# A change to a kernel

A Trainium2 kernel in raw Bass. Each change is traced through the code before it is run; then its result is given, and at the end why.

## The inputs

From the reference program:

~~~python
D_MODEL = 1024
BATCH = 1
SEQ = 512
DEPTH = 1
CHUNK = 64
D_MIX = D_MODEL
D_CONV = D_MIX // 2
D_GMLP = D_MIX - D_CONV
CONV_WIDTH = 31
GMLP_HEADS = 8
GMLP_HEAD_DIM = D_GMLP // GMLP_HEADS
GMLP_BLOCK = 128
N_EXPERTS = 32
TOP_K = 4
D_FF = D_MODEL
SWIGLU_ALPHA = 1.702
SWIGLU_LIMIT = 7.0
EXPERT_BLOCK = 256
EPS = 1e-5
kernel_name = "hybrid_conv_gmlp_moe_block"
_drawn_inputs = setup_inputs
def setup_inputs(seed: int = 0) -> dict:
    key = jax.random.key(seed)
    ks = jax.random.split(key, 24)
    f32 = jnp.float32
    nrm = lambda k, shape, s: jax.random.normal(k, shape, f32) * s
    L = DEPTH
    return {
        "x": nrm(ks[0], (BATCH, SEQ, D_MODEL), 1.0),
        "norm1_g": 1.0 + nrm(ks[1], (L, D_MODEL), 0.02),
        "w_in": nrm(ks[2], (L, D_MODEL, 2 * D_CONV + 2 * D_GMLP), D_MODEL ** -0.5),
        "b_in": nrm(ks[3], (L, 2 * D_CONV + 2 * D_GMLP), 0.02),
        "conv_w": nrm(ks[4], (L, CONV_WIDTH, D_CONV), CONV_WIDTH ** -0.5),
        "conv_b": nrm(ks[5], (L, D_CONV), 0.02),
        "conv_ln_g": 1.0 + nrm(ks[6], (L, D_CONV), 0.02),
        "conv_ln_b": nrm(ks[7], (L, D_CONV), 0.02),
        "sg_ln_g": 1.0 + nrm(ks[8], (L, D_GMLP), 0.02),
        "sg_ln_b": nrm(ks[9], (L, D_GMLP), 0.02),
        "sg_w": nrm(ks[10], (L, GMLP_HEADS, GMLP_BLOCK, GMLP_BLOCK), GMLP_BLOCK ** -0.5),
        "sg_b": 1.0 + nrm(ks[11], (L, GMLP_HEADS, GMLP_BLOCK), 0.1),
        "grp_g_conv": 1.0 + nrm(ks[12], (L, D_CONV), 0.02),
        "grp_g_sg": 1.0 + nrm(ks[13], (L, D_GMLP), 0.02),
        "w_out": nrm(ks[14], (L, D_MIX, D_MODEL), D_MIX ** -0.5),
        "b_out": nrm(ks[15], (L, D_MODEL), 0.02),
        "norm2_g": 1.0 + nrm(ks[16], (L, D_MODEL), 0.02),
        "w_router": nrm(ks[17], (L, D_MODEL, N_EXPERTS), D_MODEL ** -0.5),
        "b_router": nrm(ks[18], (L, N_EXPERTS), 0.01),
        "w_exp1": nrm(ks[19], (L, N_EXPERTS, D_MODEL, 2 * D_FF), D_MODEL ** -0.5),
        "b_exp1": nrm(ks[20], (L, N_EXPERTS, 2 * D_FF), 0.02),
        "w_exp2": nrm(ks[21], (L, N_EXPERTS, D_FF, D_MODEL), D_FF ** -0.5),
        "b_exp2": nrm(ks[22], (L, N_EXPERTS, D_MODEL), 0.02),
        "final_g": 1.0 + nrm(ks[23], (D_MODEL,), 0.02),
    }
def setup_inputs(seed=0):
    import zlib
    import numpy as np
    out = dict(_drawn_inputs(seed))
    spreads = {}
    factors = {'sg_ln_g': 9.952,
     'sg_ln_b': 8.276,
     'b_exp1': 6.826,
     'b_exp2': 7.837,
     'final_g': 8.454,
     'b_router': 2.913}
    for name, (base, spread) in spreads.items():
        noise = np.random.default_rng([zlib.crc32(name.encode()), seed]).standard_normal(out[name].shape)
        drawn = base * np.exp(spread * noise) if base else spread * noise
        out[name] = __import__('jax').numpy.asarray(drawn.astype(out[name].dtype))
    for name, factor in factors.items():
        out[name] = (out[name] * factor).astype(out[name].dtype)
    return out
~~~

## The kernel

This version passes the check below. Parts that the changes do not touch are left out, as marked.

~~~python
import concourse.bass as bass
from concourse import mybir
from contextlib import ExitStack
F32 = mybir.dt.float32
BF16 = mybir.dt.bfloat16
I32 = mybir.dt.int32
U32 = mybir.dt.uint32
ALU = mybir.AluOpType
ACT = mybir.ActivationFunctionType
AX = mybir.AxisListType
P = 128
SEQ, D = 512, 1024
TT = SEQ // P
KD = D // P
DC = D // 2
CT = DC // P
WIDTH = 31
HEADS, HD = 8, 64
E, TOPK = 32, 4
FF = D
SLOTS = 64
ITEMS = SEQ * TOPK // SLOTS + E
COLS = ITEMS + 1
HALF = D // 2
PAD_ROW = 2 * SEQ
ROWS = PAD_ROW + P
EPS = 1e-5
ALPHA, LIMIT = 1.702, 7.0
R_BV, R_BU = 0, 512
R_CG, R_CB, R_SG, R_SB = 1024, 1536, 2048, 2560
R_GC, R_GS = 3072, 3584
R_BO, R_G2, R_BR = 4096, 5120, 6144
R_N = R_BR + E
Q_G1, Q_BA, Q_BG, Q_CB, Q_CW = 0, 8, 12, 16, 20
Q_SB = Q_CW + CT * WIDTH
Q_N = Q_SB + HEADS
# ... lines 37 to 39 left out
C_TOK = C_T3I + 96
C_HP, C_CP = C_TOK + TT, C_TOK + TT + 1
C_N = C_CP + 1
# ... lines 43 to 60 left out
def build(nc, x_d, w_in_d, w_out_d, w_r_d, w1_d, w2_d, sgw_d, ebias_d, rows_d, fin_g_d, parts_d,
          const_d, ident_d, out_d):
    h2_d = nc.dram_tensor("h2_rows", (ROWS, HALF), F32, kind="Internal").ap()
    acc_d = nc.dram_tensor("acc_rows", (ROWS, HALF), F32, kind="Internal").ap()
    ctx = ExitStack()
    with ctx:
        def sb(name, shape, dt):
            return ctx.enter_context(nc.sbuf_tensor(name, shape, dt))
        def sem(name):
            return ctx.enter_context(nc.semaphore(name))
        w1_slot = [sb("w1_even", [P, KD * 2 * FF], F32), sb("w1_odd", [P, KD * 2 * FF], F32)]
        w2_slot = sb("w2_slot", [P, KD * D], F32)
        XR = sb("XR", [P, TT * D], F32)
        RW = sb("RW", [P, R_N], F32)
# ... lines 75 to 77 left out
        sel1 = sb("sel1", [96, SLOTS], BF16)
        sel2 = sb("sel2", [96, SLOTS], BF16)
        idx_g = sb("idx_g", [P, 1], I32)
        idx_s = sb("idx_s", [P, 1], I32)
        PS = ctx.enter_context(nc.psum_tensor("PS", [P, 8 * 512], F32))
        def bank(b, n=1):
            return PS[:, b * 512:(b + n) * 512]
# ... lines 85 to 90 left out
        S = w1_slot[1]
# ... lines 92 to 99 left out
        PADW = SEQ + WIDTH - 1
# ... lines 101 to 108 left out
        def rt(n, rows=P):
            a = S[0:rows, ro[0]:ro[0] + n]
            ro[0] += n
            return a
# ... lines 113 to 120 left out
        gate = rt(TT * TOPK).rearrange("p (t e) -> p t e", t=TT)
        hot = rt(TT * TOPK * E).rearrange("p (t k e) -> p t k e", t=TT, k=TOPK)
        mask = rt(TT * E).rearrange("p (t e) -> p t e", t=TT)
        base = rt(E)
        place = rt(TT * E).rearrange("p (t e) -> p t e", t=TT)
        picked = rt(TT * TOPK * E).rearrange("p (t k e) -> p t k e", t=TT, k=TOPK)
        dest = rt(16)
        dest_i = rt(16).bitcast(I32)
        slot_i = rt(16).bitcast(I32)
        item_i = rt(16).bitcast(I32)
        slot_f = rt(16)
        item_f = rt(16)
        n_raw = rt(P, E).bitcast(I32)
        n_sh = rt(P, E).bitcast(I32)
        n_it = rt(P, E)
        ended = rt(COLS, E)
        lim = rt(2, 96)
        began = rt(COLS, 96)
        idx_f = rt(ITEMS)
        o += 4096
        assert ro[0] <= o
        sgwT = S[:, o:o + 1024].rearrange("p (h t) -> p h t", h=HEADS)
        con = S[:, o:o + C_N]
        o += 1024
        prm = S[:, o:o + Q_N]
        o += Q_N
        w_r = S[:, o:o + KD * E].rearrange("p (k e) -> p k e", k=KD)
        o += KD * E
        bn = S[:, o:o + 8 * 6].rearrange("p (t n) -> p t n", t=8)
        o += 48
        ag = S[:, o:o + 16].rearrange("p (t n) -> p t n", t=8)
        o += 16
        assert o <= KD * 2 * FF
        x = XR[:, :].rearrange("p (t n) -> p t n", t=TT)
        ssq1, rst1, ssqc, rstc, ssqs, rsts, ssq2, rst2 = (stat[:, 4 * j:4 * j + 4] for j in range(8))
        rlc, rls, ssqf, rstf = (stat[:, 32 + 4 * j:36 + 4 * j] for j in range(4))
        mean_t = stat[:, 48:52]
        nhalf = stat[:, 56:60]
        gathered, xT, g_s, sig_s, l_s, a_s, aT, y_s = (XR[:, 512 * j:512 * j + 512] for j in range(8))
        idx_all = RW[:, 0:COLS].bitcast(I32)
        gate_all = RW[:, 72:72 + COLS]
        sel_all = RW[0:96, 144:144 + 36].bitcast(BF16)
        item_e = RW[:, 184:184 + COLS].bitcast(I32)
        last_item = RW[:, 256:256 + E].bitcast(I32)
        fin_g = RW[:, R_G2:R_G2 + D]
        fin_x = w1_slot[0][:, 0:TT * D].rearrange("p (t n) -> p t n", t=TT)
        fin_o = w1_slot[0][:, TT * D:2 * TT * D].rearrange("p (t n) -> p t n", t=TT)
        x_loaded = [sem(f"x_loaded{t}") for t in range(TT)]
        win_loaded = [sem(f"win_loaded{q}") for q in range(4)]
        rows_loaded, small_loaded, sgw_loaded = sem("rows_loaded"), sem("small_loaded"), sem("sgw_loaded")
        eb_loaded, wout_loaded, con_loaded = sem("eb_loaded"), sem("wout_loaded"), sem("con_loaded")
        wr_loaded, fin_loaded = sem("wr_loaded"), sem("fin_loaded")
        w1_loaded = [[sem(f"w1_loaded{s}_{k}") for k in range(KD)] for s in range(2)]
        w2_loaded = [sem(f"w2_loaded{q}") for q in range(4)]
        pads_stored, h2_stored, acc_stored = sem("pads_stored"), sem("h2_stored"), sem("acc_stored")
        out_stored = sem("out_stored")
        nhalf_set, zero_set, sgw_masked, eb_split = sem("nhalf_set"), sem("zero_set"), sem("sgw_masked"), sem("eb_split")
        x_sumsq, x_rstd, x_normed, xb_ready = sem("x_sumsq"), sem("x_rstd"), sem("x_normed"), sem("xb_ready")
        ht_psum, ht_v, ht_a = sem("ht_psum"), sem("ht_v"), sem("ht_a")
        gate_psum, value_psum, gate_sig, glu_done = sem("gate_psum"), sem("value_psum"), sem("gate_sig"), sem("glu_done")
        tap_done, conv_done = sem("tap_done"), sem("conv_done")
        v_psum, v_biased, v_gelu, v_stats, v_rstd, v_std, v_ready = (sem(n) for n in (
            "v_psum", "v_biased", "v_gelu", "v_stats", "v_rstd", "v_std", "v_ready"))
        u_psum, u_biased, u_gelu = sem("u_psum"), sem("u_biased"), sem("u_gelu")
        c_psum, c_stats, c_rstd, c_std, c_ln, c_silu, c_sumsq, c_scale, c_normed, cT_psum, cT_ready = (
            sem(n) for n in ("c_psum", "c_stats", "c_rstd", "c_std", "c_ln", "c_silu", "c_sumsq",
                             "c_scale", "c_normed", "cT_psum", "cT_ready"))
        mix_psum, mix_done, s_sumsq, s_scale, s_normed, sT_psum, sT_ready = (sem(n) for n in (
            "mix_psum", "mix_done", "s_sumsq", "s_scale", "s_normed", "sT_psum", "sT_ready"))
        o_psum, x2_ready, x2_sumsq, x2_rstd, h2_ready, h2T_psum, h2T_ready, lg_psum = (sem(n) for n in (
            "o_psum", "x2_ready", "x2_sumsq", "x2_rstd", "h2_ready", "h2T_psum", "h2T_ready", "lg_psum"))
        top_ready, ex_ready, hot_ready = sem("top_ready"), sem("ex_ready"), sem("hot_ready")
        rank_psum, count_psum, n_ready, base_psum, ended_ready, e_psum = (sem(n) for n in (
            "rank_psum", "count_psum", "n_ready", "base_psum", "ended_ready", "e_psum"))
        slots_ready, slots_used, table_psum, tables_ready = (sem(n) for n in (
            "slots_ready", "slots_used", "table_psum", "tables_ready"))
        dve_step, pool_step = sem("dve_step"), sem("pool_step")
        dma_go = sem("dma_go")
        idx_set, gathered_in, x_turned, xT_ready, sel1_set, sel2_set = (sem(n) for n in (
            "idx_set", "gathered_in", "x_turned", "xT_ready", "sel1_set", "sel2_set"))
        w1_used, w2_used, mm1_done, mm2_done = sem("w1_used"), sem("w2_used"), sem("mm1_done"), sem("mm2_done")
        g_ready, l_ready, lg_ready, sig_ready, a_ready = (sem(n) for n in (
            "g_ready", "l_ready", "lg_ready", "sig_ready", "a_ready"))
        a_turned, aT_ready, y_ready, idx_s_set, y_added = (sem(n) for n in (
            "a_turned", "aT_ready", "y_ready", "idx_s_set", "y_added"))
        f_loaded = [sem(f"f_loaded{t}") for t in range(TT)]
        f_sumsq, f_rstd, f_ready = sem("f_sumsq"), sem("f_rstd"), sem("f_ready")
        block = ctx.enter_context(nc.Block())
        HC = KD // 2
        def turned(a, kk):
            h, c = kk // HC, kk % HC
            return a[:, c * P + h * SLOTS:c * P + h * SLOTS + SLOTS]
        @block.sync
        def _(sp):
            for t in range(TT):
                sp.dma_start(x[:, t, :], x_d[t * P:(t + 1) * P, :]).then_inc(x_loaded[t], 16)
            wv = w_in_d.rearrange("(k p) n -> p k n", p=P)
            def piece(q, *spans):
                for lo, hi in spans:
                    sp.dma_start(w_in[:, :, lo:hi], wv[:, :, lo:hi]).then_inc(win_loaded[q], 16)
            piece(0, (DC, DC + 256), (0, 256))
            piece(1, (DC + 256, 2 * DC), (256, DC))
            sp.dma_start(RW[:, :], rows_d.partition_broadcast(P)).then_inc(rows_loaded, 16)
            piece(2, (3 * DC, 4 * DC))
            piece(3, (2 * DC, 3 * DC))
            sp.wait_ge(zero_set, 1)
            sp.dma_start(h2_d[PAD_ROW:ROWS, :], zero_rows).then_inc(pads_stored, 16)
            sp.dma_start(acc_d[PAD_ROW:ROWS, :], zero_rows).then_inc(pads_stored, 16)
            sp.wait_ge(eb_split, 1)
            sp.wait_ge(pads_stored, 32)
            sp.dma_start(w_out[:, :, :], w_out_d.rearrange("(k p) n -> p k n", p=P)).then_inc(wout_loaded, 16)
            w1v = w1_d.rearrange("e (k p) n -> e k p n", p=P)
            w2v = w2_d.rearrange("e (q k p) n -> e q p k n", p=P, k=2)
            def load_w1(e, kk, s):
                sp.dma_start(w1_slot[s][:, kk * 2 * FF:(kk + 1) * 2 * FF], w1v[e, kk]).then_inc(w1_loaded[s][kk], 16)
            def load_w2(e, q):
                sp.dma_start(w2_slot[:, q * 2 * D:(q + 1) * 2 * D].rearrange("p (k n) -> p k n", k=2),
                             w2v[e, q]).then_inc(w2_loaded[q], 16)
# ... lines 239 to 260 left out
            def refill(e, s):
                last = sp.value_load(last_item[0:1, bass.ds(e - 2, 1)], min_val=0, max_val=ITEMS - 1)
                for kk in range(KD):
                    sp.wait_ge(w1_used, last * KD + (kk + 1))
                    load_w1(e, kk, s)
                for q in range(4):
                    sp.wait_ge(w2_used, last * 4 + (q + 1))
                    load_w2(e - 1, q)
            with sp.Fori(1, E // 2) as pair:
                refill(2 * pair, 0)
                refill(2 * pair + 1, 1)
            last = sp.value_load(last_item[0:1, E - 2:E - 1], min_val=0, max_val=ITEMS - 1)
            for q in range(4):
                sp.wait_ge(w2_used, last * 4 + (q + 1))
                load_w2(E - 1, q)
            end = sp.value_load(last_item[0:1, E - 1:E], min_val=E - 1, max_val=ITEMS - 1)
            sp.wait_ge(y_added, end * 16 + 16)
            for t in range(TT):
                sp.dma_start(fin_x[:, t, :],
# ... lines 280 to 286 left out
        def _(pool):
            g = nc.gpsimd
            steps = [0]
            def step(ins):
                steps[0] += 1
                ins.then_inc(pool_step, 1)
                pool.wait_ge(pool_step, steps[0])
            def rstd(out, ssq, n):
                step(g.tensor_scalar(out, ssq, 1.0 / n, EPS, ALU.mult, ALU.add))
                return g.tensor_tensor(out, out, nhalf[:, 0:1], ALU.pow)
# ... lines 297 to 314 left out
            pool.wait_ge(rows_loaded, 16)
            pool.wait_ge(x_normed, TT)
            pool.wait_ge(eb_split, 1)
            for t in range(TT):
                g.tensor_tensor(x[:, t, :], x[:, t, :], RW[:, R_BO:R_BO + D], ALU.add).then_inc(xb_ready, 1)
            for t in range(TT):
                for stats, j, rl, done in ((c_stats, 4 + t, rlc, c_rstd), (v_stats, t, rls, v_rstd)):
                    pool.wait_ge(stats, t + 1)
                    step(g.tensor_scalar(rl[:, t:t + 1], ag[:, j, 1:2], 1.0, EPS, ALU.mult, ALU.add))
                    g.tensor_tensor(rl[:, t:t + 1], rl[:, t:t + 1], nhalf[:, 0:1], ALU.pow).then_inc(done, 1)
            for t in range(TT):
                for std, a, rg, rb, done in ((c_std, tc, R_CG, R_CB, c_ln), (v_std, vg, R_SG, R_SB, v_ready)):
                    pool.wait_ge(std, t + 1)
                    step(g.tensor_tensor(a[:, t, :], a[:, t, :], RW[:, rg:rg + DC], ALU.mult))
                    g.tensor_tensor(a[:, t, :], a[:, t, :], RW[:, rb:rb + DC], ALU.add).then_inc(done, 1)
            for t in range(TT):
                pool.wait_ge(c_sumsq, t + 1)
                rstd(rstc[:, t:t + 1], ssqc[:, t:t + 1], DC).then_inc(c_scale, 1)
            for t in range(TT):
                pool.wait_ge(s_sumsq, t + 1)
                rstd(rsts[:, t:t + 1], ssqs[:, t:t + 1], DC).then_inc(s_scale, 1)
            for t in range(TT):
                pool.wait_ge(x2_sumsq, t + 1)
                rstd(rst2[:, t:t + 1], ssq2[:, t:t + 1], D).then_inc(x2_rstd, 1)
            pool.wait_ge(tables_ready, 1)
            pool.wait_ge(h2_stored, 16 * TT)
            pool.wait_ge(acc_stored, 16 * TT)
            pool.wait_ge(pads_stored, 32)
            end = pool.value_load(last_item[0:1, E - 1:E], min_val=E - 1, max_val=ITEMS - 1)
            def gather(j):
                g.tensor_copy(idx_g[:, :], idx_all[:, bass.ds(j, 1)]).then_inc(idx_set, 1)
                pool.wait_ge(idx_set, j + 1)
                pool.sem_inc(dma_go, 1)
                g.indirect_dma_start(gathered, None, h2_d, bass.IndirectOffsetOnAxis(idx_g[:, :].bitcast(U32), 0)
                                     ).then_inc(gathered_in, 16)
            def add_back(j):
                g.tensor_copy(idx_s[:, :], idx_all[:, bass.ds(j, 1)]).then_inc(idx_s_set, 1)
                pool.wait_ge(idx_s_set, j + 1)
                pool.wait_ge(y_ready, j + 1)
                pool.sem_inc(dma_go, 1)
                g.indirect_dma_start(acc_d, bass.IndirectOffsetOnAxis(idx_s[:, :].bitcast(U32), 0), y_s, None,
                                     compute_op=ALU.add).then_inc(y_added, 16)
            def choose(sel, j):
                return g.tensor_copy(sel[:, :], sel_all[:, bass.ds(j, 1)].broadcast_to([96, SLOTS]))
            def after_mm1(i):
                pool.wait_ge(x_turned, i + 1)
                pool.wait_ge(gathered_in, (i + 1) * 16)
                gather(i + 1)
                pool.wait_ge(mm1_done, i + 1)
                choose(sel1, i + 1).then_inc(sel1_set, 1)
            gather(0)
            choose(sel1, 0).then_inc(sel1_set, 1)
            after_mm1(0)
            choose(sel2, 0).then_inc(sel2_set, 1)
            with pool.Fori(1, end + 1) as i:
                after_mm1(i)
                pool.wait_ge(mm2_done, i)
                choose(sel2, i).then_inc(sel2_set, 1)
                pool.wait_ge(y_added, (i - 1) * 16)
                add_back(i - 1)
            pool.wait_ge(y_added, end * 16)
            add_back(end)
            pool.wait_ge(gathered_in, end * 16 + 32)
            pool.sem_inc(dma_go, 1)
            for t in range(TT):
                pool.wait_ge(f_sumsq, t + 1)
                rstd(rstf[:, t:t + 1], ssqf[:, t:t + 1], D).then_inc(f_rstd, 1)
        @block.scalar
        def _(act):
            s = nc.scalar
            act.dma_start(ident[:, :], ident_d).then_inc(small_loaded, 16)
            act.dma_start(prm, parts_d).then_inc(small_loaded, 16)
            act.dma_start(sgwT[:, :, :], sgw_d).then_inc(sgw_loaded, 16)
            act.dma_start(w_r[:, :, :], w_r_d.rearrange("(k p) e -> p k e", p=P)).then_inc(wr_loaded, 16)
            for j in range(3):
                act.dma_start(eb[32 * j:32 * j + 32, :], ebias_d).then_inc(eb_loaded, 16)
            for t in range(TT):
                act.wait_ge(x_loaded[t], 16)
                s.activation(xn[:, t, :], x[:, t, :], ACT.Square, accum_out=ssq1[:, t:t + 1]).then_inc(x_sumsq, 1)
            act.wait_ge(small_loaded, 32)
            for k in range(1, KD, 2):
                act.wait_ge(ht_psum, k + 1)
                s.activation(hT[:, k, :], bank(7), ACT.Copy, scale=prm[:, Q_G1 + k:Q_G1 + k + 1]).then_inc(ht_a, 1)
            for c in range(CT):
                act.wait_ge(gate_psum, c + 1)
                if c >= 2:
                    act.wait_ge(glu_done, c - 1)
                s.activation(gate_s[:, c % 2, :], bank(2 * (c % 2)), ACT.Sigmoid,
                             bias=prm[:, Q_BG + c:Q_BG + c + 1]).then_inc(gate_sig, 1)
            def gelu(a, t, ready, done):
                act.wait_ge(ready, t + 1)
                s.activation(a[:, t, :], a[:, t, :], ACT.Gelu).then_inc(done, 1)
            for t in range(TT):
                gelu(vg, t, v_biased, v_gelu)
            for t in range(2):
                gelu(ug, t, u_biased, u_gelu)
# ... lines 411 to 419 left out
                act.wait_ge(cT_psum, t + 1)
                s.activation(yT[:, 0:CT, t * P:(t + 1) * P], bank(t).rearrange("p (c n) -> p c n", c=CT),
                             ACT.Copy).then_inc(cT_ready, 1)
            for t in range(TT):
                act.wait_ge(mix_done, HEADS)
                s.activation(vg[:, t, :], ug[:, t, :], ACT.Square, accum_out=ssqs[:, t:t + 1]).then_inc(s_sumsq, 1)
            for t in range(TT):
                act.wait_ge(sT_psum, t + 1)
                s.activation(yT[:, CT:KD, t * P:(t + 1) * P], bank(4 + t).rearrange("p (c n) -> p c n", c=CT),
                             ACT.Copy).then_inc(sT_ready, 1)
            for t in range(TT):
                act.wait_ge(x2_ready, t + 1)
                if t == 0:
                    act.wait_ge(s_normed, TT)
                    act.wait_ge(sT_psum, TT)
                s.activation(h2[:, t, :], x[:, t, :], ACT.Square, accum_out=ssq2[:, t:t + 1]).then_inc(x2_sumsq, 1)
                act.wait_ge(h2T_psum, t + 1)
                if t >= 2:
                    act.wait_ge(lg_psum, t - 1)
                s.activation(h2T[:, t % 2, :], bank(2 * t, 2), ACT.Copy).then_inc(h2T_ready, 1)
            for t in range(TT):
                act.wait_ge(top_ready, t + 1)
                s.activation(ex[:, t, :], top[:, t, 0:TOPK], ACT.Exp, bias=negm[:, t:t + 1],
                             accum_out=exs[:, t:t + 1]).then_inc(ex_ready, 1)
            act.wait_ge(tables_ready, 1)
            end = act.value_load(last_item[0:1, E - 1:E], min_val=E - 1, max_val=ITEMS - 1)
            def turn_x(j):
                act.wait_ge(x_turned, j + 1)
                s.activation(xT, bank(2), ACT.Copy).then_inc(xT_ready, 1)
            def turn_a(j):
                act.wait_ge(a_turned, j + 1)
                s.activation(aT, bank(3), ACT.Copy).then_inc(aT_ready, 1)
            def sigmoid(j):
                act.wait_ge(g_ready, j + 1)
                s.activation(sig_s, g_s, ACT.Sigmoid, scale=ALPHA).then_inc(sig_ready, 1)
            def scale_y(j):
                act.wait_ge(mm2_done, j + 1)
                s.activation(y_s, bank(4), ACT.Copy, scale=gate_all[:, bass.ds(j, 1)]).then_inc(y_ready, 1)
            turn_x(0)
            act.wait_ge(mm1_done, 1)
            turn_x(1)
            sigmoid(0)
            with act.Fori(1, end + 1) as i:
                turn_a(i - 1)
                act.wait_ge(mm1_done, i + 1)
                turn_x(i + 1)
                act.wait_ge(a_ready, i)
                sigmoid(i)
                act.wait_ge(y_added, (i - 1) * 16)
                scale_y(i - 1)
            turn_a(end)
            act.wait_ge(y_added, end * 16)
            scale_y(end)
            for t in range(TT):
                act.wait_ge(f_loaded[t], 16)
                s.activation(fin_o[:, t, :], fin_x[:, t, :], ACT.Square, accum_out=ssqf[:, t:t + 1]).then_inc(f_sumsq, 1)
        @block.vector
        def _(dve):
            v = nc.vector
            steps = [0]
            def step(ins):
                steps[0] += 1
                ins.then_inc(dve_step, 1)
                dve.wait_ge(dve_step, steps[0])
            for t in range(TT):
                dve.wait_ge(x_rstd, t + 1)
                v.tensor_scalar(xn[:, t, :], x[:, t, :], rst1[:, t:t + 1], None, ALU.mult).then_inc(x_normed, 1)
            dve.wait_ge(small_loaded, 32)
            for k in range(0, KD, 2):
                dve.wait_ge(ht_psum, k + 1)
                v.tensor_scalar(hT[:, k, :], bank(6), prm[:, Q_G1 + k:Q_G1 + k + 1], None, ALU.mult).then_inc(ht_v, 1)
            taps = [0]
            def conv(c):
                dve.wait_ge(gate_sig, c + 1)
                dve.wait_ge(value_psum, c + 1)
                v.scalar_tensor_tensor(upad[:, c, WIDTH - 1:], bank(2 * (c % 2) + 1), prm[:, Q_BA + c:Q_BA + c + 1],
                                       gate_s[:, c % 2, :], ALU.add, ALU.mult).then_inc(glu_done, 1)
                dve.wait_ge(glu_done, c + 1)
                if c:
                    dve.wait_ge(conv_done, c)
                sums = [yc[:, c, :], acc1]
                for k in range(WIDTH):
                    w = prm[:, Q_CW + c * WIDTH + k:Q_CW + c * WIDTH + k + 1]
                    u = upad[:, c, k:k + SEQ]
                    if k >= 2:
                        dve.wait_ge(tap_done, taps[0] - 1)
                        ins = v.scalar_tensor_tensor(sums[k % 2], u, w, sums[k % 2], ALU.mult, ALU.add)
# ... lines 507 to 514 left out
            def add_bias(a, t, row, psum, done):
                dve.wait_ge(psum, t + 1)
                v.tensor_tensor(a[:, t, :], bank(4 + t), RW[:, row:row + DC], ALU.add).then_inc(done, 1)
            for c in range(3):
                conv(c)
# ... lines 520 to 543 left out
            for t in range(TT):
                dve.wait_ge(c_scale, t + 1)
                v.scalar_tensor_tensor(tc[:, t, :], tc[:, t, :], rstc[:, t:t + 1], RW[:, R_GC:R_GC + DC],
                                       ALU.mult, ALU.mult).then_inc(c_normed, 1)
            dve.wait_ge(u_gelu, TT)
# ... lines 549 to 554 left out
            for t in range(TT):
                dve.wait_ge(s_scale, t + 1)
                v.scalar_tensor_tensor(ug[:, t, :], ug[:, t, :], rsts[:, t:t + 1], RW[:, R_GS:R_GS + DC],
                                       ALU.mult, ALU.mult).then_inc(s_normed, 1)
            def residual(t):
                dve.wait_ge(o_psum, t + 1)
                dve.wait_ge(xb_ready, t + 1)
                v.tensor_tensor(x[:, t, :], bank(2 * t, 2), x[:, t, :], ALU.add).then_inc(x2_ready, 1)
            def expert_input(t):
                dve.wait_ge(x2_rstd, t + 1)
                v.scalar_tensor_tensor(h2[:, t, :], x[:, t, :], rst2[:, t:t + 1], RW[:, R_G2:R_G2 + D],
                                       ALU.mult, ALU.mult).then_inc(h2_ready, 1)
            def top4(t):
                dve.wait_ge(lg_psum, t + 1)
                step(v.tensor_tensor(lg[:, t, :], bank(2 * t)[:, 0:E], RW[:, R_BR:R_BR + E], ALU.add))
                step(v.max(top[:, t, :], lg[:, t, :]))
                v.tensor_scalar(negm[:, t:t + 1], top[:, t, 0:1], -1.0, None, ALU.mult).then_inc(top_ready, 1)
                step(v.max_index(topi[:, t, :], top[:, t, :], lg[:, t, :]))
                step(v.tensor_copy(topf[:, t, :], topi[:, t, 0:TOPK]))
                step(v.tensor_tensor(hot[:, t, :, :], topf[:, t, :].unsqueeze(2).broadcast_to([P, TOPK, E]),
                                     con[:, C_IO:C_IO + E].unsqueeze(1).broadcast_to([P, TOPK, E]), ALU.is_equal))
                v.tensor_reduce(mask[:, t, :], hot[:, t, :, :].rearrange("p k e -> p e k"), AX.X, ALU.add
                                ).then_inc(hot_ready, 1)
# ... lines 578 to 616 left out
            step(v.tensor_copy(item_f, item_i))
            step(v.tensor_copy(slot_f, slot_i))
            dve.wait_ge(h2_stored, 16 * TT)
            for t in range(TT):
                sf = slot_f.rearrange("p (t k) -> p t k", t=TT)[:, t, :].unsqueeze(2)
                jf = item_f.rearrange("p (t k) -> p t k", t=TT)[:, t, :].unsqueeze(2)
                v.tensor_tensor(slot_hot[:, t, :, :], sf.broadcast_to([P, TOPK, P]),
                                con[:, C_IO2:C_IO2 + P].unsqueeze(1).broadcast_to([P, TOPK, P]), ALU.is_equal)
                if t >= 2:
                    dve.wait_ge(slots_used, t - 1)
                b = item_hot[:, t % 2, :, :, :]
                step(v.tensor_tensor(b[:, :, 0, :], jf.broadcast_to([P, TOPK, ITEMS]),
                                     con[:, C_IO:C_IO + ITEMS].unsqueeze(1).broadcast_to([P, TOPK, ITEMS]),
                                     ALU.is_equal))
                v.tensor_scalar(b[:, :, 1, :], b[:, :, 0, :], con[:, C_TOK + t:C_TOK + t + 1], None, ALU.mult)
                v.tensor_tensor(b[:, :, 2, :], b[:, :, 0, :],
                                gate[:, t, :].unsqueeze(2).broadcast_to([P, TOPK, ITEMS]), ALU.mult
                                ).then_inc(slots_ready, 1)
            dve.wait_ge(e_psum, 1)
            step(v.tensor_copy(item_e, bank(2)[:, 0:COLS]))
            v.memset(gate_all[:, ITEMS:COLS], 0.0)
            step(v.tensor_copy(idx_all[:, ITEMS:COLS], con[:, C_CP:C_CP + 1]))
            dve.wait_ge(table_psum, 1)
            step(v.tensor_scalar(idx_f, bank(7)[:, 0:ITEMS], con[:, C_HP:C_HP + 1], con[:, C_CP:C_CP + 1],
                                 ALU.mult, ALU.add))
            step(v.tensor_tensor(idx_all[:, 0:ITEMS], idx_f, bank(7)[:, ITEMS:2 * ITEMS], ALU.add))
            v.tensor_copy(gate_all[:, 0:ITEMS], bank(7)[:, 2 * ITEMS:3 * ITEMS]).then_inc(tables_ready, 1)
            dve.wait_ge(tables_ready, 1)
            end = dve.value_load(last_item[0:1, E - 1:E], min_val=E - 1, max_val=ITEMS - 1)
            def swiglu(i):
                dve.wait_ge(mm1_done, i + 1)
                v.tensor_scalar(g_s, bank(0), LIMIT, None, ALU.min).then_inc(g_ready, 1)
                v.tensor_scalar(l_s, bank(1), LIMIT, -LIMIT, ALU.min, ALU.max).then_inc(l_ready, 1)
                dve.wait_ge(g_ready, i + 1)
                dve.wait_ge(l_ready, i + 1)
                v.scalar_tensor_tensor(l_s, l_s, 1.0, g_s, ALU.add, ALU.mult).then_inc(lg_ready, 1)
                dve.wait_ge(lg_ready, i + 1)
                dve.wait_ge(sig_ready, i + 1)
            swiglu(0)
            v.tensor_tensor(a_s, l_s, sig_s, ALU.mult).then_inc(a_ready, 1)
            with dve.Fori(1, end + 1) as i:
                dve.wait_ge(a_ready, i)
                swiglu(i)
                dve.wait_ge(a_turned, i)
                v.tensor_tensor(a_s, l_s, sig_s, ALU.mult).then_inc(a_ready, 1)
            dve.wait_ge(fin_loaded, 16)
            for t in range(TT):
                dve.wait_ge(f_rstd, t + 1)
                v.scalar_tensor_tensor(fin_o[:, t, :], fin_x[:, t, :], rstf[:, t:t + 1], fin_g,
                                       ALU.mult, ALU.mult).then_inc(f_ready, 1)
        @block.tensor
        def _(pe):
            mm, tr = nc.tensor.matmul, nc.tensor.transpose
            pe.wait_ge(small_loaded, 32)
            pe.wait_ge(x_normed, TT)
            for k in range(KD):
                if k >= 2:
                    pe.wait_ge(ht_a if k % 2 else ht_v, k // 2)
                for t in range(TT):
                    last = tr(bank(6 + k % 2)[:, t * P:(t + 1) * P], xn[:, t, k * P:(k + 1) * P], ident[:, :])
                last.then_inc(ht_psum, 1)
            pe.wait_ge(ht_v, KD // 2)
            pe.wait_ge(ht_a, KD // 2)
            for c in range(CT):
                pe.wait_ge(win_loaded[c // 2], 32)
                if c >= 2:
                    pe.wait_ge(glu_done, c - 1)
                for col, b, done in ((DC, 0, gate_psum), (0, 1, value_psum)):
                    for k in range(KD):
                        last = mm(bank(2 * (c % 2) + b), w_in[:, k, col + c * P:col + (c + 1) * P], hT[:, k, :],
                                  start=k == 0, stop=k == KD - 1)
                    last.then_inc(done, 1)
            def project(t, col):
                for k in range(KD):
                    last = mm(bank(4 + t), hT[:, k, t * P:(t + 1) * P], w_in[:, k, col:col + DC],
                              start=k == 0, stop=k == KD - 1)
                return last
            pe.wait_ge(win_loaded[2], 16)
            for t in range(TT):
                project(t, 3 * DC).then_inc(v_psum, 1)
            pe.wait_ge(win_loaded[3], 16)
            def project_u(t):
                pe.wait_ge(v_biased, t + 1)
                project(t, 2 * DC).then_inc(u_psum, 1)
# ... lines 701 to 709 left out
            def turn(src, t, b, done):
                for c in range(CT):
                    last = tr(bank(b)[:, c * P:(c + 1) * P], src[:, t, c * P:(c + 1) * P], ident[:, :])
                last.then_inc(done, 1)
# ... lines 714 to 725 left out
            def out_part(t, k0, k1):
                for k in range(k0, k1):
                    for n in range(2):
                        last = mm(bank(2 * t + n), yT[:, k, t * P:(t + 1) * P], w_out[:, k, n * 512:(n + 1) * 512],
                                  start=k == 0, stop=k == KD - 1)
                return last
# ... lines 732 to 742 left out
            def turn_h2(t):
                pe.wait_ge(h2_ready, t + 1)
                for k in range(KD):
                    last = tr(bank(2 * t, 2)[:, k * P:(k + 1) * P], h2[:, t, k * P:(k + 1) * P], ident[:, :])
                last.then_inc(h2T_psum, 1)
            def logits(t):
                pe.wait_ge(h2T_ready, t + 1)
                for k in range(KD):
                    last = mm(bank(2 * t)[:, 0:E], h2T[:, t % 2, k * P:(k + 1) * P], w_r[:, k, :],
                              start=k == 0, stop=k == KD - 1)
                last.then_inc(lg_psum, 1)
# ... lines 754 to 788 left out
            pe.wait_ge(tables_ready, 1)
            end = pe.value_load(last_item[0:1, E - 1:E], min_val=E - 1, max_val=ITEMS - 1)
            def turn_item(src, b, done):
                for c in range(HC):
                    last = tr(bank(b)[:, c * P:(c + 1) * P], src[:, c * P:(c + 1) * P], ident[:, :])
                last.then_inc(done, 1)
            def first_product(i, w, loaded, filled):
                for kk in range(KD):
                    pe.wait_ge(loaded[kk], filled * 16)
                    for b in range(2):
                        for h in range(2):
                            n = kk * 2 * FF + b * FF + h * HALF
                            last = mm(bank(b)[64 * h:64 * h + 64, :], turned(xT, kk), w[:, n:n + HALF],
                                      start=kk == 0, stop=False)
                    last.then_inc(w1_used, 1)
                pe.wait_ge(sel1_set, i + 1)
                for b in range(2):
                    for h in range(2):
                        n = b * FF + h * HALF
                        last = mm(bank(b)[64 * h:64 * h + 64, :], sel1[:, :], bias_parts[:, n:n + HALF],
                                  start=False, stop=True)
                last.then_inc(mm1_done, 1)
            def second_product(i, filled):
                for kk in range(KD):
                    if kk % 2 == 0:
                        pe.wait_ge(w2_loaded[kk // 2], filled * 16)
                    for h in range(2):
                        n = kk * D + h * HALF
                        last = mm(bank(4)[64 * h:64 * h + 64, :], turned(aT, kk), w2_slot[:, n:n + HALF],
                                  start=kk == 0, stop=False)
                    if kk % 2:
                        last.then_inc(w2_used, 1)
                pe.wait_ge(sel2_set, i + 1)
                for h in range(2):
                    n = 2 * FF + h * HALF
                    last = mm(bank(4)[64 * h:64 * h + 64, :], sel2[:, :], bias_parts[:, n:n + HALF],
                              start=False, stop=True)
                last.then_inc(mm2_done, 1)
            pe.wait_ge(gathered_in, 16)
            turn_item(gathered, 2, x_turned)
            pe.wait_ge(xT_ready, 1)
            pe.wait_ge(eb_split, 1)
            first_product(0, w1_slot[0], w1_loaded[0], 1)
            pe.wait_ge(gathered_in, 32)
            turn_item(gathered, 2, x_turned)
            with pe.Fori(1, end + 1) as i:
                e = pe.value_load(item_e[0:1, bass.ds(i, 1)], min_val=0, max_val=E - 1)
                e_before = pe.value_load(item_e[0:1, bass.ds(i - 1, 1)], min_val=0, max_val=E - 1)
                pe.wait_ge(xT_ready, i + 1)
                pe.wait_ge(l_ready, i)
                with pe.If(e % 2 == 0):
                    first_product(i, w1_slot[0], w1_loaded[0], e // 2 + 1)
                with pe.Else():
                    first_product(i, w1_slot[1], w1_loaded[1], e // 2 + 1)
                pe.wait_ge(a_ready, i)
                turn_item(a_s, 3, a_turned)
                pe.wait_ge(gathered_in, (i + 2) * 16)
                turn_item(gathered, 2, x_turned)
                pe.wait_ge(aT_ready, i)
                pe.wait_ge(y_ready, i - 1)
                second_product(i - 1, e_before + 1)
            pe.wait_ge(a_ready, end + 1)
            turn_item(a_s, 3, a_turned)
            pe.wait_ge(aT_ready, end + 1)
            pe.wait_ge(y_ready, end)
            second_product(end, E)
def kernel(**inputs):
    import numpy as np
    import concourse.bacc as bacc
    from concourse.bass_utils import run_bass_kernel_spmd as run
    nc = bacc.Bacc("TRN2", target_bir_lowering=False, num_devices=1)
    a = {k: np.asarray(v) for k, v in inputs.items()}
    const, ident = shape_constants(np)
    def by_partition(row):
        return row.reshape(-1, P).T
    b_in = a["b_in"][0]
    rows = np.concatenate([
        b_in[3 * DC:], b_in[2 * DC:3 * DC], a["conv_ln_g"][0], a["conv_ln_b"][0], a["sg_ln_g"][0], a["sg_ln_b"][0],
        a["grp_g_conv"][0], a["grp_g_sg"][0], a["b_out"][0], a["norm2_g"][0], a["b_router"][0]])
    conv_w = a["conv_w"][0].reshape(WIDTH, CT, P).transpose(2, 1, 0).reshape(P, CT * WIDTH)
    parts = np.concatenate([
        by_partition(a["norm1_g"][0]), by_partition(b_in[:DC]), by_partition(b_in[DC:2 * DC]),
        by_partition(a["conv_b"][0]), conv_w, a["sg_b"][0].T], axis=1)
    arrays = {
        "x": a["x"][0], "w_in": a["w_in"][0], "w_out": a["w_out"][0], "w_r": a["w_router"][0],
        "w1": a["w_exp1"][0], "w2": a["w_exp2"][0],
        "sgw": a["sg_w"][0].transpose(2, 0, 1),
        "ebias": np.concatenate([a["b_exp1"][0], a["b_exp2"][0]], axis=1),
        "rows": rows, "fin_g": a["final_g"], "parts": parts, "const": const, "ident": ident,
    }
    arrays = {f"{k}_in": np.ascontiguousarray(v) for k, v in arrays.items()}
    args = [nc.dram_tensor(k, v.shape, mybir.dt.from_np(v.dtype), kind="ExternalInput").ap()
            for k, v in arrays.items()]
    out = nc.dram_tensor("out", (SEQ, D), F32, kind="ExternalOutput").ap()
    build(nc, *args, out)
    r = run(nc, [arrays], core_ids=[0])
    return r.results[0]["out"].reshape(1, SEQ, D)
~~~

## The check

Each version is built for the chip and then run in the instruction-level simulator with its race detector on. The run must end, and the outputs must be finite and agree with the reference within bounds. A version can fail by a data race, a semaphore race, a deadlock, NaN or inf, wrong values, a read of memory that it has not written, or a refusal by the build. The simulator fills memory that was never written with NaN and refuses most reads of bytes that still belong to an earlier tile.

## Change 1, to the kernel above

~~~diff
--- before.py
+++ after.py
@@ -156,7 +156,8 @@
         rlc, rls, ssqf, rstf = (stat[:, 32 + 4 * j:36 + 4 * j] for j in range(4))
         mean_t = stat[:, 48:52]
         nhalf = stat[:, 56:60]
-        gathered, xT, g_s, sig_s, l_s, a_s, aT, y_s = (XR[:, 512 * j:512 * j + 512] for j in range(8))
+        staged, xT, g_s, sig_s, l_s, a_s, aT, y_s = (XR[:, 512 * j:512 * j + 512] for j in range(8))
+        gathered = RW[:, 512:1024]
         idx_all = RW[:, 0:COLS].bitcast(I32)
         gate_all = RW[:, 72:72 + COLS]
         sel_all = RW[0:96, 144:144 + 36].bitcast(BF16)
@@ -196,8 +197,8 @@
             "slots_ready", "slots_used", "table_psum", "tables_ready"))
         dve_step, pool_step = sem("dve_step"), sem("pool_step")
         dma_go = sem("dma_go")
-        idx_set, gathered_in, x_turned, xT_ready, sel1_set, sel2_set = (sem(n) for n in (
-            "idx_set", "gathered_in", "x_turned", "xT_ready", "sel1_set", "sel2_set"))
+        idx_set, gathered_in, x_staged, x_turned, xT_ready, sel1_set, sel2_set = (sem(n) for n in (
+            "idx_set", "gathered_in", "x_staged", "x_turned", "xT_ready", "sel1_set", "sel2_set"))
         w1_used, w2_used, mm1_done, mm2_done = sem("w1_used"), sem("w2_used"), sem("mm1_done"), sem("mm2_done")
         g_ready, l_ready, lg_ready, sig_ready, a_ready = (sem(n) for n in (
             "g_ready", "l_ready", "lg_ready", "sig_ready", "a_ready"))
@@ -350,26 +351,34 @@
             def add_back(j):
                 g.tensor_copy(idx_s[:, :], idx_all[:, bass.ds(j, 1)]).then_inc(idx_s_set, 1)
                 pool.wait_ge(idx_s_set, j + 1)
-                pool.wait_ge(y_ready, j + 1)
+                pool.wait_ge(y_ready, j + 2)
                 pool.sem_inc(dma_go, 1)
                 g.indirect_dma_start(acc_d, bass.IndirectOffsetOnAxis(idx_s[:, :].bitcast(U32), 0), y_s, None,
                                      compute_op=ALU.add).then_inc(y_added, 16)
             def choose(sel, j):
                 return g.tensor_copy(sel[:, :], sel_all[:, bass.ds(j, 1)].broadcast_to([96, SLOTS]))
+            def after_staged(j):
+                pool.wait_ge(x_staged, j)
+                gather(j)
             def after_mm1(i):
-                pool.wait_ge(x_turned, i + 1)
-                pool.wait_ge(gathered_in, (i + 1) * 16)
-                gather(i + 1)
                 pool.wait_ge(mm1_done, i + 1)
                 choose(sel1, i + 1).then_inc(sel1_set, 1)
+            def change_sel2(i):
+                pool.wait_ge(mm2_done, i)
+                choose(sel2, i).then_inc(sel2_set, 1)
             gather(0)
             choose(sel1, 0).then_inc(sel1_set, 1)
+            after_staged(1)
             after_mm1(0)
             choose(sel2, 0).then_inc(sel2_set, 1)
-            with pool.Fori(1, end + 1) as i:
+            after_staged(2)
+            after_mm1(1)
+            change_sel2(1)
+            add_back(0)
+            with pool.Fori(2, end + 1) as i:
+                after_staged(i + 1)
                 after_mm1(i)
-                pool.wait_ge(mm2_done, i)
-                choose(sel2, i).then_inc(sel2_set, 1)
+                change_sel2(i)
                 pool.wait_ge(y_added, (i - 1) * 16)
                 add_back(i - 1)
             pool.wait_ge(y_added, end * 16)
@@ -455,16 +464,21 @@
             def scale_y(j):
                 act.wait_ge(mm2_done, j + 1)
                 s.activation(y_s, bank(4), ACT.Copy, scale=gate_all[:, bass.ds(j, 1)]).then_inc(y_ready, 1)
+            act.sem_inc(y_ready, 1)
             turn_x(0)
             act.wait_ge(mm1_done, 1)
             turn_x(1)
             sigmoid(0)
-            with act.Fori(1, end + 1) as i:
+            def activate(i):
                 turn_a(i - 1)
                 act.wait_ge(mm1_done, i + 1)
                 turn_x(i + 1)
                 act.wait_ge(a_ready, i)
                 sigmoid(i)
+            activate(1)
+            scale_y(0)
+            with act.Fori(2, end + 1) as i:
+                activate(i)
                 act.wait_ge(y_added, (i - 1) * 16)
                 scale_y(i - 1)
             turn_a(end)
@@ -652,9 +666,17 @@
                 v.scalar_tensor_tensor(l_s, l_s, 1.0, g_s, ALU.add, ALU.mult).then_inc(lg_ready, 1)
                 dve.wait_ge(lg_ready, i + 1)
                 dve.wait_ge(sig_ready, i + 1)
+            def stage(j):
+                dve.wait_ge(gathered_in, j * 16 + 16)
+                v.tensor_copy(staged, gathered).then_inc(x_staged, 1)
+            stage(0)
+            dve.wait_ge(x_turned, 1)
+            stage(1)
             swiglu(0)
             v.tensor_tensor(a_s, l_s, sig_s, ALU.mult).then_inc(a_ready, 1)
             with dve.Fori(1, end + 1) as i:
+                dve.wait_ge(x_turned, i + 1)
+                stage(i + 1)
                 dve.wait_ge(a_ready, i)
                 swiglu(i)
                 dve.wait_ge(a_turned, i)
@@ -824,13 +846,13 @@
                     last = mm(bank(4)[64 * h:64 * h + 64, :], sel2[:, :], bias_parts[:, n:n + HALF],
                               start=False, stop=True)
                 last.then_inc(mm2_done, 1)
-            pe.wait_ge(gathered_in, 16)
-            turn_item(gathered, 2, x_turned)
+            pe.wait_ge(x_staged, 1)
+            turn_item(staged, 2, x_turned)
             pe.wait_ge(xT_ready, 1)
             pe.wait_ge(eb_split, 1)
             first_product(0, w1_slot[0], w1_loaded[0], 1)
-            pe.wait_ge(gathered_in, 32)
-            turn_item(gathered, 2, x_turned)
+            pe.wait_ge(x_staged, 2)
+            turn_item(staged, 2, x_turned)
             with pe.Fori(1, end + 1) as i:
                 e = pe.value_load(item_e[0:1, bass.ds(i, 1)], min_val=0, max_val=E - 1)
                 e_before = pe.value_load(item_e[0:1, bass.ds(i - 1, 1)], min_val=0, max_val=E - 1)
@@ -842,15 +864,15 @@
                     first_product(i, w1_slot[1], w1_loaded[1], e // 2 + 1)
                 pe.wait_ge(a_ready, i)
                 turn_item(a_s, 3, a_turned)
-                pe.wait_ge(gathered_in, (i + 2) * 16)
-                turn_item(gathered, 2, x_turned)
+                pe.wait_ge(x_staged, i + 2)
+                turn_item(staged, 2, x_turned)
                 pe.wait_ge(aT_ready, i)
-                pe.wait_ge(y_ready, i - 1)
+                pe.wait_ge(y_ready, i)
                 second_product(i - 1, e_before + 1)
             pe.wait_ge(a_ready, end + 1)
             turn_item(a_s, 3, a_turned)
             pe.wait_ge(aT_ready, end + 1)
-            pe.wait_ge(y_ready, end)
+            pe.wait_ge(y_ready, end + 1)
             second_product(end, E)
 def kernel(**inputs):
     import numpy as np
~~~

### Trace

1. Hunks in order.
- Names: `staged` takes `XR[:, 0:512]`, the old home of `gathered`. `gathered` moves to `RW[:, 512:1024]`.
- One new semaphore, `x_staged`.
- Pool: `add_back` waits `y_ready` at `j + 2`. Gathers move to `after_staged(j)`, dropping the Pool waits on `x_turned` and `gathered_in`. Trip 1 is peeled and the loop starts at 2.
- ACT: `act.sem_inc(y_ready, 1)` before the item work. Trip 1 is peeled, without its zero-valued `y_added` wait.
- DVE: `stage(j)` copies `gathered` to `staged`, once per item and one ahead.
- PE: turns `staged`, waits `x_staged`, and has `y_ready` thresholds one higher.

2. Do the new bytes of `gathered` hold live data? The overlays in `RW` are `idx_all` 0:COLS, `gate_all` from 72, `sel_all` 144:180, `item_e` from 184, and `last_item` 256:288. ITEMS = 512*4/64+32 = 64 and COLS = 65, so all end by 288. `fin_g` is 5120:6144. Columns 512:1024 are the `R_BU` row, whose natural reader is the u bias add on DVE through `add_bias`. That precedes `tables_ready` in DVE order, with its result passed to ACT's gelu and the mix. Pool waits `tables_ready` before `gather(0)`. Some of the code between is left out, but no printed line reads `R_BU` later. Width 512 F32 equals `HALF`, so the indirect DMA shape is unchanged.

3. Is the first write of `staged` safe over `x[:, 0, 0:512]`? The store into `acc_d` has to finish reading `x`. Pool waits `acc_stored`, then issues `gather(0)`. DVE waits `gathered_in` 16 before `v.tensor_copy(staged, gathered)`. The chain holds. ACT's `xT` write waits `x_turned` 1, which follows PE's `x_staged` 1, which follows that same chain. So the other XR overlays inherit the order too.

4. Gather against stage. `gather(j)` for j ≥ 1 follows `pool.wait_ge(x_staged, j)`, and `x_staged` = j means `stage(j-1)` has finished reading `gathered`. The overwrite is ordered. Does the rewrite of `idx_g` still wait for the earlier DMA, now that `pool.wait_ge(gathered_in, ...)` is gone? `stage(j-1)` itself waited `gathered_in` at 16j, the full count of gathers 0..j-1, before its increment. Thus DMA j-1 has landed before Pool passes. With one gather in flight at a time, partial increments of two DMAs cannot mix in `gathered_in`, which is the hazard the Trainium skill's DMA page describes for a shared semaphore.

5. Stage against turn. PE increments `x_turned` to 1 (item 0), 2 (item 1), then i+2 in trip i. DVE waits 1 before `stage(1)`, and i+1 before `stage(i+1)` in trip i. At i=1: wait 2, item 1 turned, then item 2 is written. At i=end: wait end+1, item `end` turned, then end+1 is written. PE reads after `x_staged` 1, 2, then i+2, and trip i turns item i+1, whose stage raises the count to i+2. Values match. The next `x_staged` increment needs both a later gather and a later turn, so neither waiter can be overrun.

6. First trips for a cycle.
- Pool: gather 0, sel1 0, wait `x_staged` 1, gather 1, wait `mm1_done` 1.
- DVE: stage 0, wait `x_turned` 1, wait `gathered_in` 32, stage 1, then `swiglu(0)`.
- PE: turn 0, wait `xT_ready` 1 (ACT), product 0, wait `x_staged` 2, turn 1. `stage(1)` does not need product 0, and Pool issued gather 1 before waiting on `mm1_done`.
- Pool then: sel1 1, sel2 0, `x_staged` 2, gather 2.
- DVE trip 1: `x_turned` 2, `gathered_in` 48, stage 2, then `swiglu(1)` needs `mm1_done` 2.
- PE trip 1: `xT_ready` 2 from `turn_x(1)`, `l_ready` 1, `sel1_set` 2, product 1, `a_ready` 1, turn a, `x_staged` 3, turn 2, `aT_ready` 1, `y_ready` 1 from the seed, second product 0.
- ACT `activate(1)`: a turned, `mm1_done` 2, `x_turned` 3, `a_ready` 1, sigmoid after `g_ready` 2, then `scale_y(0)` after `mm2_done` 1, giving `y_ready` 2.
- Pool: `mm1_done` 2, `mm2_done` 1, `add_back(0)` on `y_ready` 2. Every wait is met.

7. Middle trip, i=10: gather 11 comes after `add_back(8)` in Pool order. Could DVE trip 10, held at `gathered_in` 192, stop what `add_back(8)` needs? That needs `y_ready` 10, which is `scale_y(8)` in ACT trip 9. ACT trip 9 needs `x_turned` 11, `a_ready` 9 and `g_ready` 10. `g_ready` 10 is `swiglu(9)` in DVE trip 9, already issued. `x_turned` 11 is PE trip 9, needing `x_staged` 11 = stage 10 in DVE trip 9, fed by gather 10 in Pool trip 9. `mm2_done` 9 is the end of PE trip 9, needing `y_ready` 9, earlier. No edge leads back to trip 10.

8. Last trip. Pool trip `end` gathers end+1, so end+2 gathers in total, and the closing wait is `end * 16 + 32` = 16(end+2). Index end+1 ≤ 64 is inside COLS. `end` ≥ 31, so the peeled trip always exists. DVE's trip `end` stages end+1, and PE's trip `end` consumes it. No gather or stage is left unwaited.

9. `y_ready` numbering. Seed 1 plus `scale_y(0..k)` gives k+2. `add_back(j)` waits j+2: correct. PE before `second_product(i-1)` must have item i-2 out of bank 4, which is count i: the wait is `i`. The tail waits end+1, meaning `scale_y(end-1)`: correct. Can two different increments satisfy PE's wait for 1? `scale_y(0)` needs `mm2_done` 1, which comes after that PE wait, so only the seed can. Wait 2 in `add_back(0)` needs both. The third increment, `scale_y(1)`, needs `y_added` 16, issued only after Pool's wait, and `mm2_done` 2, after PE's. The seed runs on the sequencer and signals no data, so the skill's warning about trailing sequencer increments does not apply.

10. `y_s` and `idx_s`. `scale_y(0)` has no earlier DMA to wait for. `scale_y(1)` in ACT trip 2 waits `y_added` 16. Pool trip 2 waits 16 before `add_back(1)` rewrites `idx_s`. Successive accumulating DMAs therefore stay serial, as the peeled one is first.

11. Selectors: `choose(sel1, i+1)` still follows `mm1_done` i+1, and `change_sel2(i)` still follows `mm2_done` i. The peeled calls use 1 and 1. Pool's dropped `x_turned` wait guarded the old `gathered` read by PE, and PE no longer reads it.

12. Operand legality: `tensor_copy` F32 [128, 512] SBUF to SBUF on DVE, disjoint, and neighbours on DVE touch neither buffer. The values are copied bit for bit. Transposing from `staged` has the same shape as before. One more semaphore leaves the printed total under the 256 on the core, of which some are reserved.

13. Weighing. No fault was found in order, counts, bounds or values. The riskiest access is the DMA into `RW[:, 512:1024]` with `idx_g` reused, closed by `pool.wait_ge(x_staged, j)` behind `dve.wait_ge(gathered_in, j * 16 + 16)`. Residual doubt lies in the left-out lines that might use those RW columns, and in how the seeded `y_ready` is judged. The forecast is a pass.

Verdict before the run: it passes the check (chance of passing: 85 in 100).

### Result

The version passed the check.

## Why change 1 passed

A near version deadlocked:

~~~text
DeadlockException: Deadlock detected!
simulate(): machine quiescent with 16 timeline(s) still parked — deadlock:
  Core 0: ACT waits for PE, PE waits for DVE, DVE waits for ACT.
  The program has branches, so an instruction said to be still to come may never run.
  Core 0: ACT is stuck at I-853 (Activation, kernel.py:457): x_turned (Sem212) is 2 and must be >= 3. PE I-2183 (Matmult, kernel.py:815) would add 1, but comes 3 instructions after I-2180, where PE is stuck.
  Core 0: PE is stuck at I-2180 (Matmult, kernel.py:815): x_staged (Sem211) is 2 and must be >= 3. DVE I-1502 (TensorCopy, kernel.py:671) would add 1, but comes 3 instructions after I-1494, where DVE is stuck.
[cut]
~~~

From that version to this one:

~~~diff
--- before.py
+++ after.py
@@ -676,10 +676,10 @@
             v.tensor_tensor(a_s, l_s, sig_s, ALU.mult).then_inc(a_ready, 1)
             with dve.Fori(1, end + 1) as i:
+                dve.wait_ge(x_turned, i + 1)
+                stage(i + 1)
                 dve.wait_ge(a_ready, i)
                 swiglu(i)
                 dve.wait_ge(a_turned, i)
                 v.tensor_tensor(a_s, l_s, sig_s, ALU.mult).then_inc(a_ready, 1)
-                dve.wait_ge(x_turned, i + 1)
-                stage(i + 1)
             dve.wait_ge(fin_loaded, 16)
             for t in range(TT):
~~~

The riskiest place is where DVE copies item `i + 1` within trip `i`. ACT runs `turn_x(i + 1)` before `sigmoid(i)`. `turn_x(i + 1)` waits `x_turned` at `i + 2`, which PE raises only after `pe.wait_ge(x_staged, i + 2)`, the increment of `stage(i + 1)`. `swiglu(i)` ends with `dve.wait_ge(sig_ready, i + 1)`, so `stage(i + 1)` must stand before it on the in-order DVE queue, and it does.

The near version put the stage at the end of the trip. In trip 1, ACT held at `x_turned` 2 of 3, and PE held at `x_staged` 2 of 3. The DVE TensorCopy that would supply the third count sat behind I-1494, where DVE was stuck waiting for ACT. The message does not name that semaphore; it is likely `sig_ready` at 2.

In this version the early stage waits only `x_turned` `i + 1`, reached in the previous PE trip (before the loop for `i` = 1), and `gathered_in`. Its gather needs `x_staged` `i + 1`, also already given. The rule comes from the code's waits, and the message shows the same cycle.

The buffers stay safe too. `gather(j)` follows `x_staged` `j`, and the stage that gives it waited for all 16 increments of each earlier gather.

The trace in hindsight. The forecast was right. Step 6 decided it: it walks trip 1 with stage 2 before `swiglu(1)` and finds each wait met. Step 7 repeats this for a middle trip with correct counts. Neither step says that the reverse order would close a cycle.

Step 12 is false in "neighbours on DVE touch neither buffer": `stage(0)` and `stage(1)` are neighbours and both read `gathered` and write `staged`. `dve.wait_ge(x_turned, 1)` and the `gathered_in` wait order them.

Step 2 rested partly on left-out lines for readers of `RW[:, 512:1024]`. The pass settles that doubt and the one about the seeded `y_ready` for the simulator; no chip run was made.

To carry over. When a copy stage for the next item is added to a software-pipelined loop, check that its place on the in-order engine queue comes before any wait whose producer, through the other engines, needs that same copy first.
